# A change to a kernel

A Trainium2 kernel in raw Bass. Each change is traced through the code before it is run; then its result is given, and at the end why.

## The inputs

From the reference program:

~~~python
D_MODEL = 1024
BATCH = 1
SEQ = 256
DEPTH = 1
CHUNK = 64
ATTN_HEADS = 8
ATTN_KV_HEADS = 2
HEAD_DIM = 64
ATTN_WIDTH = ATTN_HEADS * HEAD_DIM
KV_WIDTH = ATTN_KV_HEADS * HEAD_DIM
ATTN_SCALE = HEAD_DIM ** -0.5
IDX_HEADS = 4
IDX_DIM = 64
IDX_ROPE_DIM = 32
IDX_SCALE = (IDX_HEADS ** -0.5) * (IDX_DIM ** -0.5)
IDX_TOPK_MAX = 256
QUERY_BLOCK = 128
POOL_GROUPS = 4
POOL_WINDOWS = (2, 4, 8, 16)
POOL_WIDTH = 512
POOL_GROUP_DIM = POOL_WIDTH // POOL_GROUPS
N_EXPERTS = 32
TOP_K = 4
EXPERT_DIM = D_MODEL
SWIGLU_ALPHA = 1.702
SWIGLU_LIMIT = 7.0
EXPERT_BLOCK = 256
ROPE_THETA = 10000.0
NORM_EPS = 1e-6
IN_SPLITS = (ATTN_WIDTH, KV_WIDTH, KV_WIDTH, IDX_HEADS * IDX_DIM, IDX_DIM, IDX_HEADS, POOL_WIDTH, D_MODEL, D_MODEL)
IN_WIDTH = ATTN_WIDTH + 2 * KV_WIDTH + IDX_HEADS * IDX_DIM + IDX_DIM + IDX_HEADS + POOL_WIDTH + 2 * D_MODEL
kernel_name = "hybrid_dsa_pool_moe_block"
_drawn_inputs = setup_inputs
def setup_inputs(seed: int = 0) -> dict:
    key = jax.random.key(seed)
    ks = jax.random.split(key, 24)
    L = DEPTH
    def normal(k, shape, scale):
        return jax.random.normal(k, shape, jnp.float32) * scale
    x = normal(ks[0], (BATCH, SEQ, D_MODEL), 1.0)
    offsets = jax.random.randint(ks[1], (BATCH, 1), 0, 16, dtype=jnp.int32) * CHUNK
    positions = jnp.arange(SEQ, dtype=jnp.int32)[None, :] + offsets
    return {
        "x": x,
        "positions": positions,
        "norm1_g": 1.0 + normal(ks[2], (L, D_MODEL), 0.05),
        "w_in": normal(ks[3], (L, D_MODEL, IN_WIDTH), D_MODEL ** -0.5),
        "q_norm_g": 1.0 + normal(ks[4], (L, HEAD_DIM), 0.05),
        "k_norm_g": 1.0 + normal(ks[5], (L, HEAD_DIM), 0.05),
        "idx_k_norm_g": 1.0 + normal(ks[6], (L, IDX_DIM), 0.05),
        "idx_k_norm_b": normal(ks[7], (L, IDX_DIM), 0.05),
        "w_branch_attn": normal(ks[8], (L, ATTN_WIDTH, D_MODEL), ATTN_WIDTH ** -0.5),
        "pool_mix_w": normal(ks[9], (L, POOL_GROUPS, POOL_GROUP_DIM, POOL_GROUP_DIM), POOL_GROUP_DIM ** -0.5),
        "pool_scale": 1.0 + normal(ks[10], (L, POOL_WIDTH), 0.05),
        "w_branch_pool": normal(ks[11], (L, POOL_WIDTH, D_MODEL), POOL_WIDTH ** -0.5),
        "w_out": normal(ks[12], (L, D_MODEL, D_MODEL), D_MODEL ** -0.5),
        "norm2_g": 1.0 + normal(ks[13], (L, D_MODEL), 0.05),
        "router_w": normal(ks[14], (L, D_MODEL, N_EXPERTS), D_MODEL ** -0.5),
        "router_b": normal(ks[15], (L, N_EXPERTS), 0.01),
        "w_gate_up": normal(ks[16], (L, N_EXPERTS, D_MODEL, 2 * EXPERT_DIM), D_MODEL ** -0.5),
        "b_gate_up": normal(ks[17], (L, N_EXPERTS, 2 * EXPERT_DIM), 0.02),
        "w_down": normal(ks[18], (L, N_EXPERTS, EXPERT_DIM, D_MODEL), EXPERT_DIM ** -0.5),
        "b_down": normal(ks[19], (L, N_EXPERTS, D_MODEL), 0.02),
    }
def setup_inputs(seed=0):
    import zlib
    import numpy as np
    out = dict(_drawn_inputs(seed))
    spreads = {}
    factors = {'q_norm_g': 2.762, 'b_gate_up': 5.549, 'b_down': 6.459}
    for name, (base, spread) in spreads.items():
        noise = np.random.default_rng([zlib.crc32(name.encode()), seed]).standard_normal(out[name].shape)
        drawn = base * np.exp(spread * noise) if base else spread * noise
        out[name] = __import__('jax').numpy.asarray(drawn.astype(out[name].dtype))
    for name, factor in factors.items():
        out[name] = (out[name] * factor).astype(out[name].dtype)
    return out
~~~

## The kernel

This version passes the check below. Parts that the changes do not touch are left out, as marked.

~~~python
import concourse.bass as bass
from concourse import mybir
from contextlib import ExitStack
P = 128
SEQ = 256
D = 1024
NB = SEQ // P
KC = D // P
HEADS, KV, HD = 8, 2, 64
IH, ID, IROPE = 4, 64, 32
CHUNK = 64
N_SEL = 64
GROUPS, PW = 4, 512
WINDOWS = (2, 4, 8, 16)
E, TOPK = 32, 4
T = 64
PAIRS = E // 2
BANK = 512
# ... lines 19 to 24 left out
K_IDENT, K_TRI, K_ONES, K_IOTA, K_INVF = 0, 128, 256, 384, 448
# ... lines 26 to 28 left out
P_G1, P_PS, P_G2 = 0, 8, 12
P_W = 20
RING = 12
EXTRA = 4
SLOTS = RING + EXTRA
PRE_UNITS = 24
# ... lines 35 to 38 left out
PAD = -3.39e38
BIG_RANK = 1.0e6
TWO_PI = 6.283185307179586
# ... lines 42 to 44 left out
    c1 = 6.28125
    c2 = float(np.float32(np.floor((TWO_PI - c1) * 2.0 ** 21) / 2.0 ** 21))
    c3 = float(np.float32(TWO_PI - c1 - c2))
    return c1, c2, c3
def block_kernel(nc, x_d, pos_d, w_in, w_a, w_b, w_out, mix_d, router_d, w_gu, w_dn, b_dn,
# ... lines 50 to 53 left out
    AX = mybir.AxisListType.X
    ctx = ExitStack()
    with ctx:
        def sb(name, width, dt=f32, parts=P):
            return ctx.enter_context(nc.sbuf_tensor(name, [parts, width], dt))
        def sem(name):
            return ctx.enter_context(nc.semaphore(name))
        def v3(ap, a):
            return ap.rearrange("p (a n) -> p a n", a=a)
# ... lines 63 to 67 left out
        cols = sb("cols", P_W)
        bgu_t = sb("bgu", E * KC * 2)
        small = sb("small", 256)
        x_t = sb("x", NB * D)
        xn_t = sb("xn", NB * D)
        hT_t = sb("hT", KC * SEQ)
# ... lines 74 to 85 left out
        rt_t = sb("rt", 2 * NB * SEQ)
        big = sb("big", 6144)
        mixw_t = sb("mixw", GROUPS * P)
        posi = sb("posi", NB, i32)
        n_t = sb("n_iter", 1, i32)
        selb, selgb, selgT = (kqT_t[:, 256 * j:256 * j + 256] for j in range(3))
        rank_t = sb("rank", NB * E)
        gat_t = sb("gates", NB * E)
        ring += [siga_t, sigp_t, qo_t, hT_t]
        ident = consts[:, K_IDENT:K_IDENT + P]
        tri = consts[:, K_TRI:K_TRI + P]
        ones = consts[:, K_ONES:K_ONES + P]
        iota = consts[:, K_IOTA:K_IOTA + T]
        invf = consts[:, K_INVF:K_INVF + 32]
        x = v3(x_t[:, :], NB)
        xn = v3(xn_t[:, :], NB)
        hT = v3(hT_t[:, :], KC)
# ... lines 103 to 113 left out
        relu = v3(big[:, 0:1024], 4)
        att = [v3(big[:, 0:1024], HEADS), v3(xn_t[:, :], HEADS)]
        PT = [big[:, 1024:2048].rearrange("p (k h q) -> p k h q", k=1, h=HEADS),
              big[:, 2048:4096].rearrange("p (k h q) -> p k h q", k=2, h=HEADS)]
        work = v3(big[:, 5632:6144], NB)
        mixedT, pooledT = v3(big[:, 0:1024], GROUPS), v3(big[:, 1024:2048], GROUPS)
        rtmp = [big[:, 1024 + 512 * j:1536 + 512 * j] for j in range(4)]
        angs = [big[:, 3072 + 64 * j:3136 + 64 * j] for j in range(6)]
        cos_t, sin_t = small[:, 0:64], small[:, 64:128]
        xg = big[:, 0:1024]
        xgT = v3(big[:, 1024:2048], KC)
        gu_sb = big[:, 2048:3072]
        gu1 = big[:, 3072:4096].rearrange("p (c g s) -> p c g s", c=KC, g=2)
        actT = v3(big[:, 4096:5120], KC)
        dsb = big[:, 5120:6144]
        sg = v3(kvqi_t[:, 0:512], KC)
        up1 = v3(kvqi_t[:, 512:1024], KC)
        sel = selb[:, :].rearrange("p (b e s) -> p b e s", b=NB, e=2)
        selg = selgb[:, :].rearrange("p (b e s) -> p b e s", b=NB, e=2)
        rank, gat = v3(rank_t[:, :], NB), v3(gat_t[:, :], NB)
        bgu = bgu_t[:, :].rearrange("p (e c g) -> p e c g", e=E, c=KC)
        bd_sb = q_t[0:E, :]
        rw = v3(pool_t[:, 0:KC * E], KC)
        bank = [ctx.enter_context(nc.psum_tensor(f"bank{j}", [P, BANK], f32)) for j in range(8)]
        PAIR_BANKS = [(0, 1), (2, 3), (4, 5)]
        TB = [bank[6], bank[7]]
        unit_in = [sem(f"unit_in{s}") for s in range(SLOTS)]
        unit_used = [sem(f"unit_used{s}") for s in range(SLOTS)]
        x_in = [sem("x_in0"), sem("x_in1")]
        ident_in, cols_in, small_in, late_in = sem("ident_in"), sem("cols_in"), sem("small_in"), sem("late_in")
        rw_in, bd_in = sem("rw_in"), sem("bd_in")
        dve_step = sem("dve_step")
        xn_ready = sem("xn_ready")
        t_ready = sem("t_ready")
        t_read = [sem("t_read0"), sem("t_read1")]
        job_ready, job_read = sem("job_ready"), sem("job_read")
        ms_ready, root_ready = sem("ms_ready"), sem("root_ready")
# ... lines 151 to 156 left out
        lg_ready, ex_ready, gates_ready = sem("lg_ready"), sem("ex_ready"), sem("gates_ready")
        n_ready = sem("n_ready")
        chosen_ready = sem("chosen_ready")
        gatesT_ready, gatesT_read = sem("gatesT_ready"), sem("gatesT_read")
# ... lines 161 to 163 left out
        gu_done = [sem("guA_done"), sem("guB_done")]
        gu_copied = [[sem(f"gu{e}{h}_copied") for h in range(2)] for e in "AB"]
        clipped = sem("clipped")
        sig_ready, act_ready = sem("sig_ready"), sem("act_ready")
        up_ready, prod_ready = sem("up_ready"), sem("prod_ready")
        down_done = sem("down_done")
        d_copied = [sem("d_copied0"), sem("d_copied1")]
        JOBS = ["TA0", "TA1", "S0", "S1", "G0", "G1", "TB0", "TB1", "X0", "X1", "Y0", "Y1", "Y2", "Y3"]
        done = {j: sem(f"{j}_done") for j in JOBS}
        read = {j: sem(f"{j}_read") for j in JOBS}
        groups = [(C_K, 512), (C_KI, 68), (C_Q, 512), (C_POOL, 512),
                  (C_GA, 512), (C_GA + 512, 512), (C_GP, 512), (C_GP + 512, 512)]
        def pre_unit_src(u):
            if u < 16:
                c0, n = groups[u // 2]
# ... lines 179 to 182 left out
            return w[r:r + 2 * P, :].rearrange("(k p) n -> p k n", p=P), 2 * D
        def pair_unit_src(p, u):
            if u < 16:
                row = (2 * p + u // 8) * D + (u % 8) * P
                return w_gu[bass.ds(row, P), :]
            j = u - 16
            row = (2 * p + j % 2) * D + (j // 2) * 2 * P
# ... lines 190 to 196 stand in the diff
            eng.wait_ge(t_read[1], n // 2)
        PRE_TURNS = PRE_UNITS // RING
        block = ctx.enter_context(nc.Block())
# ... lines 200 to 208 stand in the diff
                s = u % RING
                if u >= RING:
                    sp.wait_ge(unit_used[s], u // RING)
                src, w = pre_unit_src(u)
                k = 4 if u < 16 else 2
                sp.dma_start(v3(ring[s][:, 0:w], k), src).then_inc(unit_in[s], 16)
            def pair_unit(p, v):
                s, u = v % SLOTS, v % PAIR_UNITS
# ... lines 217 to 223 stand in the diff
                    sp.wait_ge(unit_used[s], PRE_TURNS)
                elif s == RING:
                    sp.wait_ge(t_ready, TJ_M + 4)
                elif s == RING + 2:
                    sp.wait_ge(job_ready, 2 * (BJ_WA + NB))
                elif s == RING + 3:
                    sp.wait_ge(t_ready, TJ_R[1] + 1)
                pair_unit(0, s)
            sp.wait_ge(n_ready, 1)
            n = sp.value_load(n_t[0:1, 0:1], min_val=PAIRS, max_val=4 * PAIRS)
            n2 = sp.snap(n // 2)
# ... lines 235 to 239 left out
            with sp.Fori(0, n2 - 1) as it:
# ... lines 241 to 244 left out
                next_turn(after, 3 * it, 3)
            next_turn(PAIRS - 2, 3 * n2, -2)
            next_turn(PAIRS - 2, 3 * n2, -1)
            credit = sp.snap(n + 1)
            for j in range(4):
                b, h = j // 2, j % 2
                sp.wait_ge(read[f"Y{j}"], credit)
                sp.dma_start(out_d[b * P:(b + 1) * P, 512 * h:512 * h + 512], x[:, b, 512 * h:512 * h + 512]).then_inc(out_done, 16)
# ... lines 253 to 261 stand in the diff
            pool_e.wait_ge(t_ready, TJ_Q + 2)
            pool_e.dma_start(q_t[0:E, :], b_dn).then_inc(bd_in, 16)
            pool_e.wait_ge(t_ready, TJ_MIX + 2)
            pool_e.dma_start(rw, router_d.rearrange("(k p) e -> p k e", p=P)).then_inc(rw_in, 16)
        @block.scalar
        def _(act):
# ... lines 268 to 273 stand in the diff
            for s in (*gu_copied[0], act_ready):
                act.sem_inc(s, 1)
            for b in range(NB):
                act.wait_ge(x_in[b], 16)
                nc.scalar.activation(xn[:, b, :], x[:, b, :], ACT.Square, accum_out=small[:, 128 + b:129 + b]).then_inc(xn_ready, 1)
            root(128, 2, 1)
# ... lines 280 to 282 left out
            act.wait_ge(root_ready, 2)
# ... lines 284 to 289 left out
            def gate_job(j, dst, half):
                for b in range(NB):
                    act.wait_ge(job_ready, 2 * j + b + 1)
                    src = bank[PAIR_BANKS[j % 3][b]][:, :]
                    nc.scalar.activation(dst[:, b, half * 512:half * 512 + 512], src, ACT.Sigmoid,
                                         scale=small[:, 128 + b:129 + b]).then_inc(job_read, 1)
# ... lines 296 to 321 left out
            for b in range(NB):
                act.wait_ge(att_masked, b + 1)
                for h in range(HEADS):
                    nc.scalar.activation(att[b][:, h, :], att[b][:, h, :], ACT.Exp,
                                         bias=small[:, 156 + 8 * b + h:157 + 8 * b + h],
                                         accum_out=small[:, 172 + 8 * b + h:173 + 8 * b + h]).then_inc(att_exp, 1)
# ... lines 328 to 334 left out
            for b in range(NB):
                tcopy(TJ_O + b, attnT[:, :, b * P:b * P + P])
            for j in (0, 2):
                tcopy(TJ_M + j, hT[:, 0:4, (j // 2) * P:(j // 2) * P + P])
# ... lines 339 to 355 stand in the diff
            def take_gather(count):
                for h in range(2):
                    take(f"G{h}", xg[:, h * 512:h * 512 + 512], TB[h][:, :], count)
            take_gather(1)
            act.wait_ge(n_ready, 1)
            n = act.value_load(n_t[0:1, 0:1], min_val=PAIRS, max_val=4 * PAIRS)
            with act.Fori(0, n) as it:
                c1 = act.snap(it + 1)
                c2 = act.snap(it + 2)
                c21 = act.snap(2 * it + 1)
                c22 = act.snap(2 * it + 2)
                def copy_gu(e):
                    act.wait_ge(gu_done[e], c1)
                    nc.scalar.activation(gu_sb[:, 0:512], bank[2 * e][:, :], ACT.Copy).then_inc(gu_copied[e][0], 1)
                def sigmoid(count):
                    act.wait_ge(clipped, count)
                    nc.scalar.activation(sg, gu1[:, :, 0, :], ACT.Sigmoid, scale=ALPHA).then_inc(sig_ready, 1)
                copy_gu(0)
                for h in range(2):
                    take(f"S{h}", selgT[:, h * P:h * P + P], TB[h][:, 0:P], c1)
                sigmoid(c21)
                copy_gu(1)
                sigmoid(c22)
                take_gather(c2)
                act.wait_ge(down_done, c1)
                nc.scalar.activation(dsb[:, 0:512], bank[4][:, :], ACT.Copy).then_inc(d_copied[0], 1)
        @block.vector
        def _(dve):
            steps = [0]
            def step(ins):
                steps[0] += 1
                ins.then_inc(dve_step, 1)
                dve.wait_ge(dve_step, steps[0])
            V = nc.vector
            def root_and_reciprocal(col, n, scale, which):
                V.tensor_scalar(small[:, col:col + n], small[:, col:col + n], scale, EPS, ALU.mult, ALU.add).then_inc(ms_ready, 1)
                dve.wait_ge(root_ready, 2 * which - 1)
                V.reciprocal(small[:, col:col + n], small[:, col:col + n]).then_inc(root_ready, 1)
                dve.wait_ge(root_ready, 2 * which)
            def gained(j, c0, b, gain):
                dve.wait_ge(t_ready, j + 1)
                g = cols[:, gain + c0:gain + c0 + 4].unsqueeze(2).to_broadcast([P, 4, P])
                V.tensor_tensor(hT[:, c0:c0 + 4, b * P:b * P + P], v3(TB[j % 2][:, :], 4), g, ALU.mult).then_inc(t_read[j % 2], 1)
# ... lines 399 to 511 left out
            for b in range(NB):
                nk = P * (b + 1)
# ... lines 514 to 523 left out
            for j in range(2):
                dve.wait_ge(t_ready, TJ_POOL + j + 1)
                V.tensor_tensor(pooledT[:, 2 * j:2 * j + 2, :], v3(TB[(TJ_POOL + j) % 2][:, :], 2),
                                cols[:, P_PS + 2 * j:P_PS + 2 * j + 2].unsqueeze(2).to_broadcast([P, 2, SEQ]),
                                ALU.mult).then_inc(t_read[(TJ_POOL + j) % 2], 1)
            dve.wait_ge(job_read, 16)
            def gated(j0, b, gate):
                j = j0 + b
                for h in range(2):
                    dve.wait_ge(job_ready, 2 * j + 1 + h)
                    V.tensor_tensor(gate[:, b, 512 * h:512 * h + 512], bank[PAIR_BANKS[j % 3][h]][:, :],
                                    gate[:, b, 512 * h:512 * h + 512], ALU.mult).then_inc(job_read, 1)
            for b in range(NB):
                gated(BJ_WA, b, siga)
            for b in range(NB):
                gated(BJ_WB, b, sigp)
                dve.wait_ge(job_read, 2 * (BJ_WB + b) + 2)
# ... lines 541 to 547 stand in the diff
                    V.tensor_tensor(x[:, b, 512 * h:512 * h + 512], bank[PAIR_BANKS[j % 3][h]][:, :],
# ... lines 549 to 569 stand in the diff
                                       in1=rows[:, R_RB:R_RB + E], op0=ALU.mult, op1=ALU.add).then_inc(t_read[j % 2], 1)
# ... lines 571 to 604 stand in the diff
                    g = cols[:, P_G2 + 4 * h:P_G2 + 4 * h + 4].unsqueeze(2).to_broadcast([P, 4, P])
                    V.tensor_tensor(xgT[:, 4 * h:4 * h + 4, :], v3(TB[h][:, :], 4), g, ALU.mult).then_inc(read[f"X{h}"], 1)
            def add_bias(b, banks, freed):
                for h in range(2):
                    dve.wait_ge(bd_ready, 2 * b + h + 1)
# ... lines 610 to 615 stand in the diff
                dve.wait_ge(d_copied[h], 1)
                dve.wait_ge(gu_copied[1][h], 1)
            n = dve.value_load(n_t[0:1, 0:1], min_val=PAIRS, max_val=4 * PAIRS)
            with dve.Fori(0, n) as it:
                c1 = dve.snap(it + 1)
                c2 = dve.snap(it + 2)
                here = dve.snap(it % PAIRS)
                after = dve.snap((it + 1) % PAIRS)
                dve.wait_ge(sel_ready, c1)
                dve.wait_ge(read["Y3"], c1)
                g = gat[:, :, bass.ds(2 * here, 2)].unsqueeze(3).to_broadcast([P, NB, 2, T])
                V.tensor_tensor(selg, sel, g, ALU.mult).then_inc(selg_ready, 1)
                rk = rank[:, :, bass.ds(2 * here, 2)]
                V.tensor_scalar(rk, rk, float(T), None, ALU.subtract).then_inc(rank_down, 1)
                dve.wait_ge(selg_ready, c1)
                dve.wait_ge(rank_down, c1)
                dve.wait_ge(done["G1"], c1)
                make_sel(after)
                def swiglu(e):
                    name = "AB"[e]
                    cnt = dve.snap(2 * it + 1 + e)
                    dve.wait_ge(gu_done[e], c1)
                    V.tensor_copy(gu_sb[:, 512:1024], bank[2 * e + 1][:, :]).then_inc(gu_copied[e][1], 1)
                    if e == 1:
                        dve.wait_ge(act_ready, dve.snap(2 * it + 2))
                    for h in range(2):
                        j = f"T{name}{h}"
                        dve.wait_ge(done[j], c1)
                        bias = bgu[:, bass.ds(2 * here + e, 1), 4 * h:4 * h + 4, :].rearrange("p e c g -> p (e c) g")
                        V.tensor_tensor(gu1[:, 4 * h:4 * h + 4, :, :], v4(TB[h][:, :], 4, 2),
                                        bias.unsqueeze(3).to_broadcast([P, 4, 2, T]), ALU.add).then_inc(read[j], 1)
# ... lines 647 to 668 left out
        def _(pe):
            MM = nc.tensor.matmul
# ... lines 671 to 673 left out
            def t_job(j):
                assert j == tj[0], (j, tj[0])
                tj[0] += 1
                if j >= 2:
                    pe.wait_ge(t_read[j % 2], j // 2)
                return TB[j % 2]
            def transposes(j, srcs):
                dst = t_job(j)
                for k, s in enumerate(srcs):
                    ins = nc.tensor.transpose(dst[:, k * P:k * P + P], s, ident)
                ins.then_inc(t_ready, 1)
            def unit(u):
                s = u % RING
                pe.wait_ge(unit_in[s], 16 * (u // RING + 1))
                return ring[s]
            def free_unit(u, ins):
                ins.then_inc(unit_used[u % RING], 1)
# ... lines 691 to 697 stand in the diff
                    u = 2 * j + half
                    w = v3(unit(u)[:, 0:4 * n], 4)
                    for b in range(NB):
                        for k in range(4):
# ... lines 702 to 707 stand in the diff
                            ins.then_inc(job_ready, 1)
# ... lines 709 to 720 stand in the diff
                        ins = MM(bank[PAIR_BANKS[j % 3][h]][:, :], lhs[:, k, b * P:b * P + P], w[:, k % 2, 512 * h:512 * h + 512],
                                 start=k == 0, stop=k == nk - 1)
                        if k == nk - 1:
                            ins.then_inc(job_ready, 1)
                    if b == NB - 1 and k % 2 == 1 and k < nk - 1:
                        free_unit(u, ins)
                if b == NB - 1:
# ... lines 728 to 739 stand in the diff
            pe.wait_ge(roped, 3)
            transposes(TJ_QI, [kvqi[:, b, 256 + P * g:256 + P * g + P] for b in range(NB) for g in range(2)])
            transposes(TJ_KI, [kidup[:, b, :] for b in range(NB)])
            short_read(pe, TJ_KI + 1)
            for b in range(NB):
                nk = P * (b + 1)
                for par in range(2):
                    dst = t_job((TJ_L0, TJ_L1)[b] + par)
                    for i in range(2):
                        h = 2 * i + par
                        r = 64 * (h % 2)
                        ins = MM(dst[:, i * nk:i * nk + nk], qiT[r:r + 64, h // 2, b * P:b * P + P], kiT_t[r:r + 64, 0:nk],
# ... lines 752 to 759 left out
            for b in range(NB):
                nk = P * (b + 1)
                per = BANK // nk
                for g in range(HEADS // per):
                    dst = t_job((TJ_S0 if b == 0 else TJ_S1) + g)
                    h0 = 4 * (g // 2) + g % 2 if b == 1 else g
                    for i in range(per):
                        h = h0 + 2 * i
                        r = 64 * (h % 2)
                        ins = MM(dst[:, i * nk:i * nk + nk], qT[r:r + 64, h // 2, b * P:b * P + P], kT[r:r + 64, h // 4, 0:nk],
# ... lines 770 to 789 left out
            for b in range(NB):
                dst = t_job(TJ_O + b)
                for kv in range(KV):
                    for par in range(2):
                        for kb in range(b + 1):
                            h0 = 4 * kv + par
                            ins = MM(dst[64 * par:64 * par + 64, kv * 2 * P:(kv + 1) * 2 * P],
# ... lines 797 to 799 left out
            for j in range(2):
                dst = t_job(TJ_POOL + j)
                for i in range(2):
                    g = 2 * j + i
                    ins = MM(dst[:, i * SEQ:(i + 1) * SEQ], mixw[:, g, :], mixedT[:, g, :], start=True, stop=True)
# ... lines 805 to 808 left out
            for b in range(NB):
                branch(b, BJ_WB, 18, 4, pooledT)
            def turn_merged(b):
                pe.wait_ge(merged_ready, b + 1)
                for g in range(2):
                    transposes(TJ_M + 2 * b + g, [siga[:, b, (4 * g + k) * P:(4 * g + k + 1) * P] for k in range(4)])
            def turn_x2(b):
                pe.wait_ge(x2_ready, b + 1)
                for g in range(2):
# ... lines 818 to 847 stand in the diff
                for h in range(2):
                    for b in range(NB):
                        ins = MM(TB[h][:, :], selb[:, b * P:b * P + P], xn[:, b, 512 * h:512 * h + 512], start=b == 0, stop=b == NB - 1)
                    ins.then_inc(done[f"G{h}"], 1)
            def turn(name, src, h):
                for k in range(4):
                    c = 4 * h + k
                    ins = nc.tensor.transpose(TB[h][:, k * P:k * P + P], src[:, c * P:c * P + P], ident)
                ins.then_inc(done[f"{name}{h}"], 1)
            def bias(j):
                b, h = j // 2, j % 2
                MM(bank[4 - 2 * b + h][:, :], rt_t[0:E, 256 + b * P:256 + b * P + P], bd_sb[:, 512 * h:512 * h + 512],
                   start=True, stop=True).then_inc(bd_ready, 1)
            def pair_step(count, it, half, turns, turns_in, with_bias):
                c1 = count(2 * it + (half + 1))
                c2 = count(2 * it + (half + 2))
# ... lines 864 to 871 left out
                def gate_up(e, k):
                    s = landed(8 * e + k)
                    for h in range(2):
                        for g in range(2):
                            ins = MM(bank[2 * e + h][T * g:T * g + T, :], xgT[:, k, T * e:T * e + T],
                                     ring[s][:, D * g + 512 * h:D * g + 512 * h + 512], start=k == 0, stop=k == KC - 1)
                    ins.then_inc(unit_used[s], 1)
                for h in range(2):
                    pe.wait_ge(gu_copied[0][h], c1)
                for k in range(KC):
# ... lines 882 to 889 stand in the diff
                    pe.wait_ge(gu_copied[1][h], c1)
                for k in range(2):
                    gate_up(1, k)
                for h in range(2):
                    pe.wait_ge(read[f"Y{2 + h}"], c1)
                    pe.wait_ge(gu_copied[0][h], c2)
                    turn("TA", gu_sb, h)
                pe.wait_ge(selg_ready, c1)
                for b in range(NB):
                    pe.wait_ge(read[f"TA{b}"], c1)
                    nc.tensor.transpose(TB[b][:, 0:P], selgb[:, b * P:b * P + P], ident).then_inc(done[f"S{b}"], 1)
# ... lines 901 to 904 left out
                for h in range(2):
                    pe.wait_ge(read[f"S{h}"], c1)
                    pe.wait_ge(gu_copied[1][h], c2)
                    turn("TB", gu_sb, h)
                for h in range(2):
                    pe.wait_ge(read[f"TB{h}"], c1)
                gather(c2)
                for h in range(2):
                    pe.wait_ge(read[f"G{h}"], c2)
                for h in range(2):
                    turn("X", xg, h)
                pe.wait_ge(act_ready, a3)
                pe.wait_ge(d_copied[0], c1)
                pe.wait_ge(d_copied[1], c1)
                for k2 in range(KC // 2):
                    ws = []
                    for e in range(2):
                        ws.append(landed(16 + 2 * k2 + e))
                    for k in range(2):
                        c = 2 * k2 + k
                        for h in range(2):
                            for e in range(2):
                                ins = MM(bank[4 + h][T * e:T * e + T, :], actT[:, c, T * e:T * e + T],
                                         v3(ring[ws[e]][:, :], 2)[:, k, 512 * h:512 * h + 512], start=c == 0, stop=c == KC - 1)
                                if k == 1 and h == 1:
                                    ins.then_inc(unit_used[ws[e]], 1)
                all_used(23)
                pe.sem_inc(down_done, 1)
                pe.wait_ge(d_copied[0], c2)
                pe.wait_ge(d_copied[1], c2)
                for j in range(4):
                    b, h = j // 2, j % 2
                    if b == 0:
                        pe.wait_ge(read[f"X{h}"], c2)
                    else:
                        pe.wait_ge(read[f"Y{h}"], c2)
                    MM(TB[h][:, :], selgT[:, b * P:b * P + P], dsb[:, 512 * h:512 * h + 512],
                       start=True, stop=True).then_inc(done[f"Y{j}"], 1)
            gather(1)
# ... lines 944 to 960 stand in the diff
    import numpy as np
    t = np.zeros((P, K_W), np.float32)
    t[:, K_IDENT:K_IDENT + P] = np.eye(P)
    t[:, K_TRI:K_TRI + P] = np.triu(np.ones((P, P)), 1)
    t[:, K_ONES:K_ONES + P] = 1.0
    t[:, K_IOTA:K_IOTA + T] = np.arange(T)
# ... lines 967 to 975 left out
def kernel(**inputs):
# ... lines 977 to 983 left out
    cols = np.concatenate([a["norm1_g"].reshape(KC, P).T, a["pool_scale"].reshape(GROUPS, P).T,
# ... lines 985 to 1001 left out
~~~

## The check

Each version is built for the chip and then run in the instruction-level simulator with its race detector on. The run must end, and the outputs must be finite and agree with the reference within bounds. A version can fail by a data race, a semaphore race, a deadlock, NaN or inf, wrong values, a read of memory that it has not written, or a refusal by the build. The simulator fills memory that was never written with NaN and refuses most reads of bytes that still belong to an earlier tile. The race detector takes semaphore waits and drains, with what follows from them, as order. Queue order serves between TensorE's matmuls and transposes, except in the row-tile case below; on another engine it does not order a compute instruction's write after an earlier compute instruction's read, whatever the distance. It also counts as data races, when nothing orders them, two engines on one PSUM bank and 32-partition quadrant, reads included; two matmuls from different row tiles of one tiling mode into one bank and quadrant; and two Pool instructions in which different Q7 cores both read or both write the same 16 partitions, the cores being counted from each operand's start partition. A wait on an engine's compute instruction covers its earlier compute instructions. Most reads of SBUF or PSUM bytes last written under another tensor's name are refused, padding included.

## Change 1, to the kernel above

~~~diff
--- before.py
+++ after.py
@@ -190,7 +190,7 @@
             return w_dn[bass.ds(row, 2 * P), :].rearrange("(k p) n -> p k n", p=P)
         (TJ_X, TJ_K, TJ_QI, TJ_KI, TJ_L0, TJ_L1, TJ_Q, TJ_MIX, TJ_POOL, TJ_S0, TJ_S1,
          TJ_P0, TJ_P1, TJ_O, TJ_M, TJ_H2, TJ_R, TJ_RANK) = (
-            0, 4, 5, 6, 7, 9, 11, 25, 29, 13, 15, 19, 21, 27, 31, (35, 37), (39, 40), 41)
+            0, 4, 5, 6, 7, 9, 11, 25, 29, 13, 15, 19, 21, 27, 31, (35, 39), (37, 41), (38, 42))
         BJ_WA, BJ_WB, BJ_WO = 8, 10, 12
         def short_read(eng, n):
             eng.wait_ge(t_read[0], (n + 1) // 2)
@@ -200,9 +200,6 @@
         @block.sync
         def _(sp):
             sp.dma_start(x[:, 0, :], x_d[0:P, :]).then_inc(x_in[0], 16)
-            sp.dma_start(ident, consts_d[:, 0:P]).then_inc(ident_in, 16)
-            sp.dma_start(cols[:, :], cols_d).then_inc(cols_in, 16)
-            sp.dma_start(x[:, 1, :], x_d[P:2 * P, :]).then_inc(x_in[1], 16)
             for s in range(RING, SLOTS):
                 sp.sem_inc(unit_in[s], 16 * PRE_TURNS)
             def pre_unit(u):
@@ -217,7 +214,9 @@
                 dst = ring[s][:, :] if u < 16 else v3(ring[s][:, :], 2)
                 src = pair_unit_src(p if v < PAIR_UNITS else p + 1, u)
                 sp.dma_start(dst, src).then_inc(unit_in[s], 16)
-            for u in range(PRE_UNITS):
+            pre_unit(0)
+            sp.dma_start(x[:, 1, :], x_d[P:2 * P, :]).then_inc(x_in[1], 16)
+            for u in range(1, PRE_UNITS):
                 pre_unit(u)
             for s in range(SLOTS):
                 if s < RING:
@@ -253,9 +252,11 @@
             sp.wait_ge(out_done, 64)
         @block.gpsimd
         def _(pool_e):
+            pool_e.wait_ge(unit_in[0], 16)
             pool_e.dma_start(consts[:, P:K_W], consts_d[:, P:K_W]).then_inc(small_in, 16)
             pool_e.dma_start(rows[:, :], rows_d.to_broadcast([P, R_W])).then_inc(small_in, 16)
             pool_e.dma_start(posi[:, :], pos_d).then_inc(small_in, 16)
+            pool_e.wait_ge(unit_in[2], 16)
             pool_e.dma_start(bands_t, bands_d).then_inc(late_in, 16)
             pool_e.dma_start(mixw, mix_d.rearrange("g c d -> c g d")).then_inc(late_in, 16)
             pool_e.dma_start(bgu_t[:, :], bgu_d).then_inc(late_in, 16)
@@ -268,6 +269,8 @@
             def root(col, n, which):
                 act.wait_ge(ms_ready, which)
                 nc.scalar.activation(small[:, col:col + n], small[:, col:col + n], ACT.Sqrt).then_inc(root_ready, 1)
+            act.dma_start(ident, consts_d[:, 0:P]).then_inc(ident_in, 16)
+            act.dma_start(cols[:, :], cols_d).then_inc(cols_in, 16)
             for j in JOBS:
                 if j.startswith("Y"):
                     act.sem_inc(read[j], 1)
@@ -339,17 +342,16 @@
             for b in range(NB):
                 act.wait_ge(x2_ready, b + 1)
                 nc.scalar.activation(xn[:, b, :], x[:, b, :], ACT.Square, accum_out=small[:, 128 + b:129 + b]).then_inc(xn_ready, 1)
-            root(128, 2, 4)
-            act.wait_ge(lg_ready, 1)
-            for b in range(NB):
+                root(128 + b, 1, 4 + b)
+                act.wait_ge(root_ready, 10 + 2 * b - 2)
+                act.wait_ge(xn_ready, NB + 2 * b + 1)
+                nc.scalar.activation(xn[:, b, :], x[:, b, :], ACT.Copy, scale=small[:, 128 + b:129 + b]).then_inc(xn_ready, 1)
+            for b in range(NB):
+                act.wait_ge(lg_ready, b + 1)
                 nc.scalar.activation(rt_t[:, 128 + 32 * b:160 + 32 * b], rt_t[:, 40 * b:40 * b + E], ACT.Exp,
                                      bias=small[:, 190 + b:191 + b]).then_inc(ex_ready, 1)
-            act.wait_ge(root_ready, 8)
-            act.wait_ge(xn_ready, 2 * NB)
-            for b in range(NB):
-                nc.scalar.activation(xn[:, b, :], x[:, b, :], ACT.Copy, scale=small[:, 128 + b:129 + b]).then_inc(xn_ready, 1)
             act.wait_ge(gatesT_ready, NB)
-            nc.scalar.activation(rt_t[0:E, 256:256 + SEQ], bank[0][0:E, 0:SEQ], ACT.Copy).then_inc(gatesT_read, 1)
+            nc.scalar.activation(rt_t[0:E, 256:256 + SEQ], bank[3][0:E, 0:SEQ], ACT.Copy).then_inc(gatesT_read, 1)
             def take(j, dst, src, count):
                 act.wait_ge(done[j], count)
                 nc.scalar.activation(dst, src, ACT.Copy).then_inc(read[j], 1)
@@ -541,7 +543,16 @@
                 V.tensor_tensor(siga[:, b, :], siga[:, b, :], sigp[:, b, :], ALU.add).then_inc(merged_ready, 1)
             for j in (1, 3):
                 tcopy(TJ_M + j, hT[:, 4:8, (j // 2) * P:(j // 2) * P + P])
-            for b in range(NB):
+            lgp = v3(rt_t[:, 0:80], NB)
+            rex = v3(rt_t[:, 128:192], NB)
+            rwork = v3(rt_t[:, 512:592], NB)
+            msk = v3(rt_t[:, 640:704], NB)
+            gex = v3(rt_t[:, 704:768], NB)
+            notm = v3(rt_t[:, 768:832], NB)
+            first_cnt, first_off = rt_t[:, 832:864], rt_t[:, 864:896]
+            tops = small[:, 204:220]
+            iota4 = iota.unsqueeze(1).unsqueeze(1).to_broadcast([P, NB, 2, T])
+            def residual(b):
                 j = BJ_WO + b
                 for h in range(2):
                     dve.wait_ge(job_ready, 2 * j + 1 + h)
@@ -549,21 +560,11 @@
                                     x[:, b, 512 * h:512 * h + 512], ALU.add).then_inc(job_read, 1)
                 dve.wait_ge(job_read, 2 * j + 2)
                 dve.sem_inc(x2_ready, 1)
-                if b == 0:
-                    for g in range(2):
-                        gained(TJ_H2[0] + g, 4 * g, 0, P_G2)
-            for g in range(2):
-                gained(TJ_H2[1] + g, 4 * g, 1, P_G2)
-            dve.wait_ge(xn_ready, 2 * NB)
-            root_and_reciprocal(128, 2, 1.0 / D, 4)
-            lgp = v3(rt_t[:, 0:80], NB)
-            rex = v3(rt_t[:, 128:192], NB)
-            rwork = v3(rt_t[:, 512:592], NB)
-            msk = v3(rt_t[:, 640:704], NB)
-            gex = v3(rt_t[:, 704:768], NB)
-            step(V.memset(lgp[:, :, E:E + 8], PAD))
-            tops = small[:, 204:220]
-            for b in range(NB):
+                for g in range(2):
+                    gained(TJ_H2[b] + g, 4 * g, b, P_G2)
+            def choose(b):
+                dve.wait_ge(xn_ready, NB + 2 * b + 1)
+                root_and_reciprocal(128 + b, 1, 1.0 / D, 4 + b)
                 j = TJ_R[b]
                 dve.wait_ge(t_ready, j + 1)
                 V.scalar_tensor_tensor(out=lgp[:, b, 0:E], in0=TB[j % 2][:, 0:E], scalar=small[:, 128 + b:129 + b],
@@ -571,34 +572,46 @@
                 dve.wait_ge(t_read[j % 2], j // 2 + 1)
                 step(V.max(out=tops[:, 8 * b:8 * b + 8], in_=lgp[:, b, 0:E]))
                 step(V.memset(tops[:, 8 * b + TOPK:8 * b + 8], PAD))
-            V.tensor_scalar(small[:, 190:192], v3(tops, NB)[:, :, 0], -1.0, None, ALU.mult).then_inc(lg_ready, 1)
-            for b in range(NB):
                 step(V.match_replace(out=rwork[:, b, :], in_to_replace=tops[:, 8 * b:8 * b + 8], in_values=lgp[:, b, :], imm_value=REPL))
-            V.tensor_scalar(msk, rwork[:, :, 0:E], -3.395e38, None, ALU.is_lt).then_inc(chosen_ready, 1)
-            dve.wait_ge(chosen_ready, 1)
-            dve.wait_ge(ex_ready, 2)
-            step(V.tensor_tensor(gex, rex, msk, ALU.mult))
-            step(V.tensor_reduce(out=small[:, 220:222], in_=gex, op=ALU.add, axis=AX))
-            step(V.reciprocal(small[:, 220:222], small[:, 220:222]))
-            V.tensor_tensor(gat, gex, small[:, 220:222].unsqueeze(2).to_broadcast([P, NB, E]), ALU.mult).then_inc(gates_ready, 1)
-            notm = v3(rt_t[:, 768:832], NB)
-            step(V.tensor_scalar(notm, msk, -BIG_RANK, BIG_RANK, ALU.mult, ALU.add))
-            dve.wait_ge(t_ready, TJ_RANK + 1)
-            ranks = v3(TB[TJ_RANK % 2][:, 0:SEQ], NB)[:, :, 0:E]
-            step(V.tensor_tensor(rank, ranks, notm, ALU.add))
-            iota4 = iota.unsqueeze(1).unsqueeze(1).to_broadcast([P, NB, 2, T])
+                V.tensor_scalar(msk[:, b, :], rwork[:, b, 0:E], -3.395e38, None, ALU.is_lt).then_inc(chosen_ready, 1)
+                V.tensor_scalar(small[:, 190 + b:191 + b], tops[:, 8 * b:8 * b + 1], -1.0, None, ALU.mult).then_inc(lg_ready, 1)
+                dve.wait_ge(chosen_ready, b + 1)
+            step(V.memset(lgp[:, :, E:E + 8], PAD))
+            residual(0)
+            choose(0)
+            step(V.tensor_scalar(notm[:, 0, :], msk[:, 0, :], -BIG_RANK, BIG_RANK, ALU.mult, ALU.add))
+            j = TJ_RANK[0]
+            dve.wait_ge(t_ready, j + 1)
+            V.tensor_tensor(rank[:, 0, :], TB[j % 2][:, 0:E], notm[:, 0, :], ALU.add)
+            V.tensor_copy(first_cnt, TB[j % 2][:, P:P + E])
+            V.tensor_scalar(first_off, TB[j % 2][:, P:P + E], BIG_RANK, None, ALU.add).then_inc(t_read[j % 2], 1)
+            dve.wait_ge(t_read[j % 2], j // 2 + 1)
+            residual(1)
+            choose(1)
+            step(V.scalar_tensor_tensor(out=notm[:, 1, :], in0=msk[:, 1, :], scalar=-BIG_RANK, in1=first_off, op0=ALU.mult, op1=ALU.add))
+            j = TJ_RANK[1]
+            dve.wait_ge(t_ready, j + 1)
+            step(V.tensor_tensor(rank[:, 1, :], TB[j % 2][:, 0:E], notm[:, 1, :], ALU.add))
             def make_sel(p):
                 r = rank[:, :, bass.ds(2 * p, 2)].unsqueeze(3).to_broadcast([P, NB, 2, T])
                 V.tensor_tensor(sel, iota4, r, ALU.is_equal).then_inc(sel_ready, 1)
             make_sel(0)
-            V.tensor_reduce(out=small[:, 222:223], in_=TB[TJ_RANK % 2][:, SEQ:SEQ + E], op=ALU.max, axis=AX).then_inc(t_read[TJ_RANK % 2], 1)
-            dve.wait_ge(t_read[TJ_RANK % 2], TJ_RANK // 2 + 1)
+            V.tensor_tensor(first_cnt, TB[j % 2][:, P:P + E], first_cnt, ALU.add).then_inc(t_read[j % 2], 1)
+            dve.wait_ge(t_read[j % 2], j // 2 + 1)
             cnt = small[:, 222:223]
+            step(V.tensor_reduce(out=cnt, in_=first_cnt, op=ALU.max, axis=AX))
             step(V.tensor_scalar(small[:, 223:224], cnt, float(T), None, ALU.is_gt))
             for r in (2, 3):
                 step(V.scalar_tensor_tensor(out=small[:, 223:224], in0=cnt, scalar=float(r * T), in1=small[:, 223:224], op0=ALU.is_gt, op1=ALU.add))
             V.tensor_scalar(n_t[:, :], small[:, 223:224], float(PAIRS), float(PAIRS), ALU.mult, ALU.add).then_inc(n_ready, 1)
             dve.wait_ge(n_ready, 1)
+            def make_gates():
+                dve.wait_ge(ex_ready, 2)
+                step(V.tensor_tensor(gex, rex, msk, ALU.mult))
+                step(V.tensor_reduce(out=small[:, 220:222], in_=gex, op=ALU.add, axis=AX))
+                step(V.reciprocal(small[:, 220:222], small[:, 220:222]))
+                V.tensor_tensor(gat, gex, small[:, 220:222].unsqueeze(2).to_broadcast([P, NB, E]), ALU.mult).then_inc(gates_ready, 1)
+                dve.wait_ge(gates_ready, 1)
             def take_xgT(count):
                 for h in range(2):
                     dve.wait_ge(done[f"X{h}"], count)
@@ -610,6 +623,7 @@
                     V.tensor_tensor(x[:, b, 512 * h:512 * h + 512], banks[h][:, :],
                                     x[:, b, 512 * h:512 * h + 512], ALU.add).then_inc(freed[h], 1)
             take_xgT(1)
+            make_gates()
             add_bias(0, bank[4:6], d_copied)
             add_bias(1, bank[2:4], gu_copied[1])
             for h in range(2):
@@ -691,7 +705,7 @@
             def free_banks(j):
                 if j >= 3:
                     pe.wait_ge(job_read, 2 * (j - 2))
-            def projection(j):
+            def projection(j, between=None):
                 free_banks(j)
                 n = groups[j][1]
                 for half in range(2):
@@ -702,6 +716,10 @@
                             kc = 4 * half + k
                             ins = MM(bank[PAIR_BANKS[j % 3][b]][:, 0:n], hT[:, kc, b * P:b * P + P], w[:, k, :],
                                      start=kc == 0, stop=kc == KC - 1)
+                            if between is not None and (half, b, k) == (0, 0, 1):
+                                between()
+                        if between is not None and (half, b) == (0, 0):
+                            short_read(pe, TJ_X + 4)
                         if half == 0 and b == 1:
                             free_unit(u, ins)
                         if half == 1:
@@ -709,12 +727,13 @@
                     if half == 1:
                         pe.wait_ge(job_ready, 2 * j + 2)
                         pe.sem_inc(unit_used[u % RING], 1)
-            def branch(b, j0, u0, nk, lhs, between=None):
+            def branch(b, j0, u0, nk, lhs, between=()):
                 j = j0 + b
                 free_banks(j)
                 for k in range(nk):
-                    if between is not None and k == nk // 2:
-                        between()
+                    for at, call in between:
+                        if k == at:
+                            call()
                     u = u0 + k // 2
                     w = v3(unit(u)[:, :], 2)
                     for h in range(2):
@@ -728,12 +747,14 @@
                     pe.wait_ge(job_ready, 2 * (j0 + NB))
                     pe.sem_inc(unit_used[(u0 + nk // 2 - 1) % RING], 1)
             pe.wait_ge(ident_in, 16)
-            for b in range(NB):
+            def turn_x(b):
                 pe.wait_ge(x_in[b], 16)
                 for g in range(2):
                     transposes(TJ_X + 2 * b + g, [x[:, b, (4 * g + k) * P:(4 * g + k + 1) * P] for k in range(4)])
-            short_read(pe, TJ_X + 4)
-            for j in range(4):
+            turn_x(0)
+            short_read(pe, TJ_X + 2)
+            projection(0, lambda: turn_x(1))
+            for j in range(1, 4):
                 projection(j)
             pe.wait_ge(roped, 1)
             transposes(TJ_K, [kdup[:, b, kv, :] for b in range(NB) for kv in range(KV)])
@@ -818,30 +839,28 @@
                     transposes(TJ_H2[b] + g, [x[:, b, (4 * g + k) * P:(4 * g + k + 1) * P] for k in range(4)])
             turn_merged(0)
             short_read(pe, TJ_M + 2)
-            branch(0, BJ_WO, 20, 8, hT, lambda: turn_merged(1))
-            short_read(pe, TJ_M + 4)
-            branch(1, BJ_WO, 20, 8, hT, lambda: turn_x2(0))
-            pe.wait_ge(rw_in, 16)
-            turn_x2(1)
-            for b in range(NB):
+            msk = v3(rt_t[:, 640:704], NB)
+            def router(b):
+                pe.wait_ge(rw_in, 16)
                 dst = t_job(TJ_R[b])
                 short_read(pe, TJ_H2[b] + 2)
                 for k in range(KC):
                     ins = MM(dst[:, 0:E], hT[:, k, b * P:b * P + P], rw[:, k, :], start=k == 0, stop=k == KC - 1)
                 ins.then_inc(t_ready, 1)
-            pe.wait_ge(chosen_ready, 1)
-            dst = t_job(TJ_RANK)
-            msk = v3(rt_t[:, 640:704], NB)
-            MM(dst[:, 0:E], tri, msk[:, 0, :], start=True, stop=True)
-            MM(dst[:, P:P + E], ones, msk[:, 0, :], start=True, stop=False)
-            MM(dst[:, P:P + E], tri, msk[:, 1, :], start=False, stop=True)
-            MM(dst[:, SEQ:SEQ + E], ones, msk[:, 0, :], start=True, stop=False)
-            MM(dst[:, SEQ:SEQ + E], ones, msk[:, 1, :], start=False, stop=True).then_inc(t_ready, 1)
+            def ranks(b):
+                pe.wait_ge(chosen_ready, b + 1)
+                dst = t_job(TJ_RANK[b])
+                MM(dst[:, 0:E], tri, msk[:, b, :], start=True, stop=True)
+                MM(dst[:, P:P + E], ones, msk[:, b, :], start=True, stop=True).then_inc(t_ready, 1)
+            branch(0, BJ_WO, 20, 8, hT, ((4, lambda: turn_merged(1)),))
+            short_read(pe, TJ_M + 4)
+            branch(1, BJ_WO, 20, 8, hT, ((2, lambda: turn_x2(0)), (4, lambda: router(0))))
+            ranks(0)
+            turn_x2(1)
+            router(1)
+            ranks(1)
             pe.wait_ge(job_read, 2 * (BJ_WO + NB))
-            pe.wait_ge(gates_ready, 1)
-            for b in range(NB):
-                MM(bank[0][0:E, b * P:b * P + P], gat[:, b, :], ident, start=True, stop=True).then_inc(gatesT_ready, 1)
-            short_read(pe, TJ_RANK + 1)
+            short_read(pe, TJ_RANK[1] + 1)
             pe.wait_ge(xn_ready, 3 * NB)
             def gather(count):
                 pe.wait_ge(sel_ready, count)
@@ -882,8 +901,15 @@
                     if k % 4 == 0:
                         pe.wait_ge(read[f"X{k // 4}"], c1)
                     gate_up(0, k)
-                    if with_bias and 3 <= k < 7:
-                        bias(k - 3)
+                    if with_bias and k == 2:
+                        pe.wait_ge(gates_ready, 1)
+                        for b in range(NB):
+                            MM(bank[3][0:E, b * P:b * P + P], gat[:, b, :], ident, start=True, stop=True).then_inc(gatesT_ready, 1)
+                    if with_bias and k == 3:
+                        pe.wait_ge(gatesT_read, 1)
+                        pe.wait_ge(bd_in, 16)
+                    if with_bias and 4 <= k < 8:
+                        bias(k - 4)
                 all_used(7)
                 pe.sem_inc(gu_done[0], 1)
                 for h in range(2):
@@ -944,17 +970,15 @@
             for h in range(2):
                 pe.wait_ge(read[f"G{h}"], 1)
                 turn("X", xg, h)
-            pe.wait_ge(gatesT_read, 1)
-            pe.wait_ge(bd_in, 16)
-            pe.wait_ge(n_ready, 1)
-            n = pe.value_load(n_t[0:1, 0:1], min_val=PAIRS, max_val=4 * PAIRS)
-            n2 = pe.snap(n // 2)
             def two_pairs(count, it, with_bias):
                 turns = [count(3 * it + (t + 1 + PRE_TURNS)) for t in range(3)]
                 turns_in = [count(48 * it + 16 * (t + 1 + PRE_TURNS)) for t in range(3)]
                 for half in range(2):
                     pair_step(count, it, half, turns, turns_in, with_bias and half == 0)
             two_pairs(int, 0, True)
+            pe.wait_ge(n_ready, 1)
+            n = pe.value_load(n_t[0:1, 0:1], min_val=PAIRS, max_val=4 * PAIRS)
+            n2 = pe.snap(n // 2)
             with pe.Fori(1, n2) as it:
                 two_pairs(pe.snap, it, False)
 def constant_tables():
~~~

### Trace

1. Hunks in order.
 - Index tuple: TJ_H2 becomes (35, 39), TJ_R (37, 41), TJ_RANK (38, 42).
 - Sync queue: the `ident` and `cols` DMAs leave it; `x_in[1]` now follows `pre_unit(0)`.
 - Pool: waits on `unit_in[0]` and `unit_in[2]` before its constant DMAs.
 - Scalar start: takes over the `ident` and `cols` DMAs.
 - Scalar tail: per-block Square, root and Copy; Exp per block; the gates copy reads `bank[3]`, not `bank[0]`.
 - Vector: `residual(b)` and `choose(b)` per block, new `first_cnt` and `first_off` in `rt_t[:, 832:896]`, gates delayed into `make_gates`.
 - PE: `between` hooks in `projection` and `branch`; `router(b)` and `ranks(b)`; the gates transpose moves into `pair_step` at k == 2, its wait to k == 3; `n` is loaded after the first two pairs.

2. Start. Can Pool block on `unit_in[0]`? `pre_unit(0)` and `pre_unit(2)` have u < RING, so they are issued without a wait and each full 16 arrives. A second DMA on slot 0 follows `unit_used[0]`, which PE raises only after its own wait for 16, so partial counts do not mix. `ident` and `cols` keep their semaphores, buffers and counts of 16. This closes.

3. `projection(0, lambda: turn_x(1))`. PE does jobs 0 and 1, then `short_read(pe, 2)`: t_read[0] >= 1 and t_read[1] >= 1, so the block 0 half of hT is complete. After MM (half 0, b 0, k 1) come jobs 2 and 3, each needing one earlier read on its parity. After k = 3, `short_read(pe, 4)` demands 2 and 2 before block 1 is read. The transposes write TB banks, not the pair of projection 0, so the open accumulation group is not cleared. Good.

4. Job numbering. PE order: `turn_merged(0)` 31, 32; `turn_merged(1)` 33, 34; in branch 1 at k = 2 `turn_x2(0)` 35, 36; at k = 4 `router(0)` 37; then `ranks(0)` 38, `turn_x2(1)` 39, 40, `router(1)` 41, `ranks(1)` 42. The assertion `j == tj[0]` holds. Job 38 waits for t_read[0] >= 19, the read of 36; job 42 for 21, the read of 40. The Vector waits `j // 2 + 1` are 19 for job 37, 20 for 38, 21 for 41 and 22 for 42, each exactly that job's read.

5. Does branch 1 hang on its hooks? `turn_x2(0)` needs x2_ready >= 1. `residual(0)` needs job_ready 25 and 26, both from branch 0, already issued. `router(0)` needs the two `gained` calls that end `residual(0)`. `choose(0)` needs t_ready 38, which `router(0)` gives without later PE work. `gained` for block 0 overwrites hT columns 0 to 127, while branch 1 reads 128 to 255. No cycle here.

6. Norm counts. The first two Squares leave xn_ready at 2. Then Square 0 makes 3, Copy 0 makes 4, Square 1 makes 5, Copy 1 makes 6. `choose(b)` waits for `NB + 2 * b + 1`, 3 and 5. root_ready reaches 8 after which = 4 and 10 after which = 5; Scalar waits for `10 + 2 * b - 2`, 8 and 10. PE's `3 * NB` is 6. All agree.

7. Rank arithmetic. `first_off` is count0 + 1e6; notm for block 1 is -1e6 * msk + first_off, which is count0 where chosen. These integers stay below 2^24, so fp32 is exact, and adding `tri` of block 1 gives the old rank. `first_cnt` and `first_off` end at column 896 of the 1024 in `rt_t`; both are written before use, and the t_read[0] >= 20 wait covers the writes. Each Vector instruction has at most one PSUM input.

8. The early pad memset in lgp: can an older `rt_t` reader remain? Vector has passed t_ready 35 through its copy of job 34. Job 33 waited for Scalar's read of 31, so earlier PE and Scalar work is finished. No conflict shows.

9. Bank 3 for the gates. Its last reader is `residual(1)`, and PE waits for job_read 28. `gate_up(0, k)` uses banks 0 and 1. `bias(3)` writes bank 3 only after `gatesT_read`. As bank use this is sound. The order in time remains: who must run before k == 2 is reached?

10. Follow PE after `ranks(1)`: `gather(1)` raises done["G0"] and done["G1"], then
 `pe.wait_ge(read[f"G{h}"], 1)` followed by `turn("X", xg, h)`, then `two_pairs(int, 0, True)`. The gates matmuls, `.then_inc(gatesT_ready, 1)`, stand inside `pair_step`, so PE issues them only after that wait passes.

11. Who raises read["G0"]? `take` does, called for G by `take_gather`. The initial increments cover only names for which `j.startswith("Y")`. On Scalar, the order after the Exp loop is
 `act.wait_ge(gatesT_ready, NB)`, the Copy out of `bank[3][0:E, 0:SEQ]`, the definitions of `take` and `take_gather`, and then `take_gather(1)`.
 Nothing is left out between these lines. Scalar therefore needs gatesT_ready >= 2 before its first G copy.

12. Is there another source for gatesT_ready? Its old increment, before `gather(1)`, is removed; the only printed increment is at k == 2 in `pair_step`. With values: gatesT_ready is 0, Scalar waits for 2; read["G0"] is 0, PE waits for 1. Each wait is met only by an instruction behind the other's wait.

13. Does Vector break the circle? `take_xgT(1)` waits for done["X0"] >= 1, which comes from `turn("X", xg, 0)` behind PE's wait. `make_gates()` follows it, so gates_ready stays 0 as well. Vector joins the wait. Each engine has its own instruction stream, as the Trainium skill states in its big-picture page, and a wait on a stream holds what stands behind it.

14. The rest. Loading `n` later on PE is harmless, since `two_pairs(int, 0, True)` uses plain integers. Slot RING + 3 (hT) waits for t_ready 42, after `router(1)`, the last hT reader. No earlier race was found in the per-block chain.

15. Weighing. Steps 2 to 9 leave counts and data orders sound up to `gather(1)`. The circle of steps 10 to 13 does not depend on timing: Scalar waits for the gates transpose, PE for Scalar's gather copy, Vector for PE's X transposes. The forecast is a deadlock on every schedule, before the first expert pair.

Verdict before the run: it deadlocks (chance of passing: 3 in 100).

### Result

The version deadlocked.

~~~text
DeadlockException: Deadlock detected!
simulate(): machine quiescent with 30 timeline(s) still parked — deadlock:
  core 0 I-1183: parked on SemWait { wait: SyncWait { sync_type: semaphore, id: 194, ant_name: Some("X0_done"), wait_mode: sem_ge_imm, wait_value: Some(1), wait_reg: None }, receive_overhead_ns: 7 }
  core 0 I-1860: parked on SemWait { wait: SyncWait { sync_type: semaphore, id: 204, ant_name: Some("G0_read"), wait_mode: sem_ge_imm, wait_value: Some(1), wait_reg: None }, receive_overhead_ns: 29 }
[cut]
~~~

## Trying a fix

Steps 10 to 13 found this fault. `G0_read` >= 1 (I-1860) is PE's wait before `turn("X", xg, h)`; `X0_done` >= 1 (I-1183) is Vector's in `take_xgT(1)`. Scalar's `gatesT_ready` wait is in the cut part. Scalar must finish `take_gather(1)` before taking the gates.

~~~diff
--- before.py
+++ after.py
@@ -351,6 +351,4 @@
                 nc.scalar.activation(rt_t[:, 128 + 32 * b:160 + 32 * b], rt_t[:, 40 * b:40 * b + E], ACT.Exp,
                                      bias=small[:, 190 + b:191 + b]).then_inc(ex_ready, 1)
-            act.wait_ge(gatesT_ready, NB)
-            nc.scalar.activation(rt_t[0:E, 256:256 + SEQ], bank[3][0:E, 0:SEQ], ACT.Copy).then_inc(gatesT_read, 1)
             def take(j, dst, src, count):
                 act.wait_ge(done[j], count)
@@ -360,4 +358,6 @@
                     take(f"G{h}", xg[:, h * 512:h * 512 + 512], TB[h][:, :], count)
             take_gather(1)
+            act.wait_ge(gatesT_ready, NB)
+            nc.scalar.activation(rt_t[0:E, 256:256 + SEQ], bank[3][0:E, 0:SEQ], ACT.Copy).then_inc(gatesT_read, 1)
             act.wait_ge(n_ready, 1)
             n = act.value_load(n_t[0:1, 0:1], min_val=PAIRS, max_val=4 * PAIRS)
~~~

Scalar now raises both G reads, PE turns X, Vector takes X and makes the gates, PE transposes them at k == 2, and Scalar's copy releases k == 3. Exp has already raised `ex_ready` to 2, and `gu_copied[0]` starts at 1, so neither reopens the circle. `bias(3)` still follows the read of `bank[3]`. No count or buffer changes. The remaining risk is a fault in the pair loop that the deadlock hid, partly behind left-out lines. Chance of passing: 86 in 100.

The patched version passed the check.

The run confirms the simulated order of the whole program, expert pairs included; the patched version was not run on a chip. The patch cures the fault and keeps all of the change. It adds no needless order, since PE reaches the gates matmuls only after both G reads. The printed message shows only the waits of PE and Vector; that Scalar's `gatesT_ready` wait is in the cut part is read from the code. No other printed place needs the same mend.

## Why change 1 failed

The rule that decides the case comes from the code and from the Trainium skill's overview: each engine has its own instruction stream and synchronizes through semaphores. A wait placed ahead of work that its own increment depends on can never be met.

Before the change, Vector made the gates ahead of `take_xgT(1)`, and PE's gates matmuls stood ahead of `gather(1)`, so Scalar's wait was met first. A chip would hang too (not run).

The trace in hindsight. Steps 10 to 12 decided it, and step 13 placed Vector rightly. Recounted: job 38 needs `t_read[0]` 19, job 42 needs 21; `xn_ready` runs 3 to 6; `job_read` 28 frees bank 3. Step 8 rests partly on `tcopy`, whose body is left out. The failing run stopped before the expert pairs. The patched version leaves the per-block norm, router and rank code as the change wrote it, so its pass supports the outcome of steps 2 to 9 in the simulator, bank 3 for the gates included.

To carry over. When a semaphore increment moves later on one engine's stream, list what stands between its old and new place, and check whether any wait passed there depends on an engine still waiting for that increment.
